# Interleaving of the first two output-projection pairs with the tail of both attention mixers on TensorE

A Trainium2 kernel in raw Bass, reviewed for correctness before it was run.

## The reference

~~~python
import math
import jax, jax.numpy as jnp
from jax import lax
import numpy as np
D_MODEL = 1024
BATCH = 1
SEQ = 512
DEPTH = 2
CHUNK = 64
N_MIXERS = 3
N_FOX = len(range(0, DEPTH, N_MIXERS))
N_SWA = len(range(1, DEPTH, N_MIXERS))
N_RWKV = len(range(2, DEPTH, N_MIXERS))
HEAD_DIM = 64
FOX_HEADS = D_MODEL // HEAD_DIM
FOX_QBLOCK = 128
SWA_Q_HEADS = D_MODEL // HEAD_DIM
SWA_GROUP = 8
SWA_KV_HEADS = SWA_Q_HEADS // SWA_GROUP
SWA_WINDOW = 128
SWA_BAND = SWA_WINDOW // CHUNK
SWA_QKV = (SWA_Q_HEADS + 2 * SWA_KV_HEADS) * HEAD_DIM
RWKV_HEADS = D_MODEL // HEAD_DIM
RWKV_DECAY_LORA = 64
RWKV_A_LORA = 64
RWKV_GATE_LORA = 128
RWKV_GN_EPS = 64e-5
D_FF = 2816
RMS_EPS = 1e-6
kernel_name = "hybrid_fox_swa_rwkv7_macaron"
F32 = jnp.float32
def rms_norm(x, g):
    xf = x.astype(F32)
    y = xf * lax.rsqrt(jnp.mean(xf * xf, axis=-1, keepdims=True) + RMS_EPS)
    return (y * g.astype(F32)).astype(x.dtype)
def swiglu(x, w_in, w_out):
    gate, up = jnp.split(x @ w_in, 2, axis=-1)
    return (jax.nn.silu(gate) * up) @ w_out
def fox_mixer(x, w_in, b_f, w_o):
    B, T, D = x.shape
    H, Dh, QB = FOX_HEADS, HEAD_DIM, FOX_QBLOCK
    proj = x @ w_in
    q, k, v, f_logit = jnp.split(proj, [D, 2 * D, 3 * D], axis=-1)
    to_heads = lambda t: t.reshape(B, T, H, Dh).transpose(0, 2, 1, 3)
    q, k, v = to_heads(q), to_heads(k), to_heads(v)
    log_f = jax.nn.log_sigmoid((f_logit + b_f).astype(F32))
    c = jnp.cumsum(log_f, axis=1).transpose(0, 2, 1)
    nb = T // QB
    q_blocks = q.reshape(B, H, nb, QB, Dh).transpose(2, 0, 1, 3, 4)
    c_blocks = c.reshape(B, H, nb, QB).transpose(2, 0, 1, 3)
    q_pos = jnp.arange(T).reshape(nb, QB)
    k_pos = jnp.arange(T)
    scale = HEAD_DIM ** -0.5
    def block(args):
        qb, cb, pb = args
        s = jnp.einsum('bhqd,bhkd->bhqk', qb, k, preferred_element_type=F32) * scale
        s = s + cb[..., None] - c[:, :, None, :]
        s = jnp.where(pb[:, None] >= k_pos[None, :], s, -jnp.inf)
        p = jax.nn.softmax(s, axis=-1)
        return jnp.einsum('bhqk,bhkd->bhqd', p.astype(v.dtype), v)
    o = lax.map(block, (q_blocks, c_blocks, q_pos))
    o = o.transpose(1, 0, 3, 2, 4).reshape(B, T, D)
    return (o @ w_o).astype(x.dtype)
def swa_mixer(x, w_in, b_in, sinks, w_o):
    B, T, D = x.shape
    Hkv, G, Dh = SWA_KV_HEADS, SWA_GROUP, HEAD_DIM
    proj = x @ w_in + b_in
    q, k, v = jnp.split(proj, [SWA_Q_HEADS * Dh, (SWA_Q_HEADS + Hkv) * Dh], axis=-1)
    nc = T // CHUNK
    q = q.reshape(B, nc, CHUNK, Hkv, G, Dh)
    k = k.reshape(B, nc, CHUNK, Hkv, Dh)
    v = v.reshape(B, nc, CHUNK, Hkv, Dh)
    def band(t):
        padded = jnp.pad(t, ((0, 0), (SWA_BAND - 1, 0), (0, 0), (0, 0), (0, 0)))
        return jnp.concatenate([padded[:, j:j + nc] for j in range(SWA_BAND)], axis=2)
    kb, vb = band(k), band(v)
    key_chunk = (jnp.arange(nc)[:, None] + (jnp.arange(SWA_BAND * CHUNK) // CHUNK)[None, :]
                 - (SWA_BAND - 1))
    valid = (key_chunk >= 0)[None, :, None, None, None, :]
    s = jnp.einsum('bnqhgd,bnkhd->bnhgqk', q, kb, preferred_element_type=F32) * (Dh ** -0.5)
    s = jnp.where(valid, s, -jnp.inf)
    sink = sinks.astype(F32).reshape(Hkv, G)[None, None, :, :, None, None]
    m = jnp.maximum(jnp.max(s, axis=-1, keepdims=True), sink)
    p = jnp.exp(s - m)
    p = p / (jnp.sum(p, axis=-1, keepdims=True) + jnp.exp(sink - m))
    o = jnp.einsum('bnhgqk,bnkhd->bnqhgd', p.astype(vb.dtype), vb).reshape(B, T, D)
    return (o @ w_o).astype(x.dtype)
def rwkv7_mixer(x, mu, w_rkv, w0, w1, w2, a0, a1, a2, g1, g2, k_k, k_a, r_k, gn_w, gn_b, w_o):
    B, T, D = x.shape
    H, N = RWKV_HEADS, HEAD_DIM
    xx = jnp.pad(x, ((0, 0), (1, 0), (0, 0)))[:, :-1] - x
    mix = lambda i: x + xx * mu[i]
    xrkv = jnp.stack([mix(0), mix(1), mix(2)])
    r, k, v = jnp.einsum('pbtd,pde->pbte', xrkv, w_rkv)
    xw, xa, xg = mix(3), mix(4), mix(5)
    w_log = -jax.nn.softplus(-(w0 + jnp.tanh(xw @ w1) @ w2).astype(F32)) - 0.5
    decay = jnp.exp(-jnp.exp(w_log))
    a = jax.nn.sigmoid((a0 + (xa @ a1) @ a2).astype(F32))
    g = jax.nn.sigmoid(xg @ g1) @ g2
    r, k, v = r.astype(F32), k.astype(F32), v.astype(F32)
    kk = (k * k_k.astype(F32)).reshape(B, T, H, N)
    kk = kk / jnp.maximum(jnp.sqrt(jnp.sum(kk * kk, axis=-1, keepdims=True)), 1e-12)
    k = k * (1.0 + (a - 1.0) * k_a.astype(F32))
    heads = lambda t: t.reshape(B, T, H, N)
    rh, kh, vh, ah, wh = heads(r), heads(k), heads(v), heads(a), heads(decay)
    a_vec, b_vec = -kk, kk * ah
    to_time = lambda t: jnp.moveaxis(t, 1, 0)
    def step(S, inp):
        rt, wt, kt, vt, at, bt = inp
        sa = jnp.einsum('bhvk,bhk->bhv', S, at)
        S = S * wt[:, :, None, :] + sa[..., None] * bt[:, :, None, :] + vt[..., None] * kt[:, :, None, :]
        return S, jnp.einsum('bhvk,bhk->bhv', S, rt)
    S0 = jnp.zeros((B, H, N, N), F32)
    _, y = lax.scan(step, S0, tuple(to_time(t) for t in (rh, wh, kh, vh, a_vec, b_vec)))
    y = jnp.moveaxis(y, 0, 1)
    mean = jnp.mean(y, axis=-1, keepdims=True)
    var = jnp.mean(jnp.square(y - mean), axis=-1, keepdims=True)
    y = (y - mean) * lax.rsqrt(var + RWKV_GN_EPS)
    y = y * gn_w.astype(F32).reshape(H, N) + gn_b.astype(F32).reshape(H, N)
    y = y + jnp.sum(rh * kh * r_k.astype(F32), axis=-1, keepdims=True) * vh
    y = y.reshape(B, T, D).astype(x.dtype) * g
    return (y @ w_o).astype(x.dtype)
def setup_inputs(seed: int = 0) -> dict:
    key = jax.random.key(seed)
    ks = iter(jax.random.split(key, 32))
    nrm = lambda shape, s: jax.random.normal(next(ks), shape, F32) * s
    uni = lambda shape, lo, hi: jax.random.uniform(next(ks), shape, F32, lo, hi)
    D, H = D_MODEL, FOX_HEADS
    return {
        "x": nrm((BATCH, SEQ, D), 1.0),
        "norm_g": 1.0 + nrm((DEPTH, 3, D), 0.02),
        "ffn_w_in": nrm((DEPTH, 2, D, 2 * D_FF), D ** -0.5),
        "ffn_w_out": nrm((DEPTH, 2, D_FF, D), D_FF ** -0.5),
        "fox_w_in": nrm((N_FOX, D, 3 * D + H), D ** -0.5),
        "fox_b_f": uni((N_FOX, H), 1.0, 4.0),
        "fox_w_o": nrm((N_FOX, D, D), D ** -0.5),
        "swa_w_in": nrm((N_SWA, D, SWA_QKV), D ** -0.5),
        "swa_b_in": nrm((N_SWA, SWA_QKV), 0.02),
        "swa_sinks": nrm((N_SWA, SWA_Q_HEADS), 1.0),
        "swa_w_o": nrm((N_SWA, D, D), D ** -0.5),
        "rwkv_mu": uni((N_RWKV, 6, D), 0.0, 1.0),
        "rwkv_w_rkv": nrm((N_RWKV, 3, D, D), D ** -0.5),
        "rwkv_w0": uni((N_RWKV, D), -6.0, -1.0),
        "rwkv_w1": nrm((N_RWKV, D, RWKV_DECAY_LORA), 0.1 * D ** -0.5),
        "rwkv_w2": nrm((N_RWKV, RWKV_DECAY_LORA, D), 0.1 * RWKV_DECAY_LORA ** -0.5),
        "rwkv_a0": nrm((N_RWKV, D), 0.1),
        "rwkv_a1": nrm((N_RWKV, D, RWKV_A_LORA), D ** -0.5),
        "rwkv_a2": nrm((N_RWKV, RWKV_A_LORA, D), 0.5 * RWKV_A_LORA ** -0.5),
        "rwkv_g1": nrm((N_RWKV, D, RWKV_GATE_LORA), D ** -0.5),
        "rwkv_g2": nrm((N_RWKV, RWKV_GATE_LORA, D), RWKV_GATE_LORA ** -0.5),
        "rwkv_k_k": 0.85 + nrm((N_RWKV, D), 0.05),
        "rwkv_k_a": 1.0 + nrm((N_RWKV, D), 0.05),
        "rwkv_r_k": nrm((N_RWKV, RWKV_HEADS, HEAD_DIM), 0.1),
        "rwkv_gn_w": 1.0 + nrm((N_RWKV, D), 0.02),
        "rwkv_gn_b": nrm((N_RWKV, D), 0.02),
        "rwkv_w_o": nrm((N_RWKV, D, D), D ** -0.5),
        "final_g": 1.0 + nrm((D,), 0.02),
    }
def reference(x, norm_g, ffn_w_in, ffn_w_out, fox_w_in, fox_b_f, fox_w_o,
              swa_w_in, swa_b_in, swa_sinks, swa_w_o,
              rwkv_mu, rwkv_w_rkv, rwkv_w0, rwkv_w1, rwkv_w2, rwkv_a0, rwkv_a1, rwkv_a2,
              rwkv_g1, rwkv_g2, rwkv_k_k, rwkv_k_a, rwkv_r_k, rwkv_gn_w, rwkv_gn_b, rwkv_w_o,
              final_g):
    h = x
    for i in range(DEPTH):
        kind, j = i % N_MIXERS, i // N_MIXERS
        h = h + 0.5 * swiglu(rms_norm(h, norm_g[i, 0]), ffn_w_in[i, 0], ffn_w_out[i, 0])
        u = rms_norm(h, norm_g[i, 1])
        if kind == 0:
            m = fox_mixer(u, fox_w_in[j], fox_b_f[j], fox_w_o[j])
        elif kind == 1:
            m = swa_mixer(u, swa_w_in[j], swa_b_in[j], swa_sinks[j], swa_w_o[j])
        else:
            m = rwkv7_mixer(u, rwkv_mu[j], rwkv_w_rkv[j], rwkv_w0[j], rwkv_w1[j], rwkv_w2[j],
                            rwkv_a0[j], rwkv_a1[j], rwkv_a2[j], rwkv_g1[j], rwkv_g2[j],
                            rwkv_k_k[j], rwkv_k_a[j], rwkv_r_k[j], rwkv_gn_w[j], rwkv_gn_b[j],
                            rwkv_w_o[j])
        h = h + m
        h = h + 0.5 * swiglu(rms_norm(h, norm_g[i, 2]), ffn_w_in[i, 1], ffn_w_out[i, 1])
    return rms_norm(h, final_g)
_drawn_inputs = setup_inputs
def setup_inputs(seed=0):
    import zlib
    import numpy as np
    out = dict(_drawn_inputs(seed))
    spreads = {}
    factors = {'norm_g': 2.794, 'swa_b_in': 3.353, 'swa_sinks': 8.0, 'final_g': 3.119}
    for name, (base, spread) in spreads.items():
        noise = np.random.default_rng([zlib.crc32(name.encode()), seed]).standard_normal(out[name].shape)
        drawn = base * np.exp(spread * noise) if base else spread * noise
        out[name] = __import__('jax').numpy.asarray(drawn.astype(out[name].dtype))
    for name, factor in factors.items():
        out[name] = (out[name] * factor).astype(out[name].dtype)
    return out
~~~

## The kernel before

This version passed the check below.

Parts that the change does not touch are left out, as marked.

~~~python
from contextlib import ExitStack
import numpy as np
import concourse.bass as bass
from concourse import mybir
F32 = mybir.dt.float32
F32R = mybir.dt.float32r
BF16 = mybir.dt.bfloat16
ALU = mybir.AluOpType
ACT = mybir.ActivationFunctionType
AX_X = mybir.AxisListType.X
P = 128
SEQ = 512
D = 1024
DFF = 2816
HEADS = 16
DH = 64
KV_HEADS = 2
TB = SEQ // P
KB = D // P
FB = DFF // P
PAIRS = HEADS // 2
RMS_EPS = 1e-6
QSCALE = DH ** -0.5
MASKED = -1e30
RAW = 4
SPLIT = 2
UNIT = 1024
LOOK = SPLIT
IN_BODIES = FB // 2
IN_UNITS = 4
OUT_KBS = [range(3 * u, 3 * u + 3) for u in range(6)] + [range(18, 20), range(20, 22)]
OUT_COLS = 3 * 256
OUT_BODIES = 2
WO_KBS = [range(0, 4), range(4, 8)]
WARM = 7
FIRST_ORDER = (0, 2, 1, 3)
FIRST_AT = (11264, 10240)
LAST_PAIR = (KB // 2 - 1) * len(OUT_KBS)
FFN_UNITS = IN_BODIES * IN_UNITS + (KB // 2) * len(OUT_KBS)
WO_UNITS = (KB // 2) * len(WO_KBS)
V_UNITS = 8
FOX_UNITS = 1 + V_UNITS + 2 * PAIRS + WO_UNITS
SWA_UNITS = 2 + PAIRS + WO_UNITS
FFN_BASE = [0, FFN_UNITS + FOX_UNITS, 2 * FFN_UNITS + FOX_UNITS, 3 * FFN_UNITS + FOX_UNITS + SWA_UNITS]
MIX_BASE = [FFN_UNITS, 3 * FFN_UNITS + FOX_UNITS]
FOX_BASE, SWA_BASE = MIX_BASE
FOX_KEYS = [(i + 1) * P for i in range(TB)]
FOX_BANK = [2, 2, 3, 4]
FOX_BANK_AT = [0, P, 0, 0]
FOX_P_AT = [sum(FOX_KEYS[:i]) for i in range(TB)]
CHUNK = 64
CHUNKS = SEQ // CHUNK
HALF = CHUNKS // 2
GROUP_PAIRS = PAIRS // KV_HEADS
ORDER = (3, 2, 0, 1)
def build(nc, x, gains, ffn_in, ffn_out, mix_w, fox_b, swa_bq, swa_bk, swa_bv, sinks, y):
    ctx = ExitStack()
    with ctx:
        def sb(name, shape, dt=F32):
            return ctx.enter_context(nc.sbuf_tensor(name, shape, dt))
        def sem(name):
            return ctx.enter_context(nc.semaphore(name))
# ... lines 63 to 67 left out
        V_AT, O_AT, PT_AT, K_AT, Q_AT = 0, 4096, 8192, 9216, 10240
        FOX_Q_AT = [[9216, 9216], [9728, 10240]]
        FOX_K_AT = [10752, 11264]
# ... lines 71 to 109 left out
        bank = [ctx.enter_context(nc.psum_tensor(f"bank{b}", [P, 512], F32)) for b in range(8)]
# ... lines 111 to 154 left out
        zeroed = sem("zeroed")
        qk_scaled = sem("qk_scaled")
        qk_hi_ready = sem("qk_hi_ready")
        qk_copied = sem("qk_copied")
# ... lines 159 to 169 left out
        o_hi_ready = sem("o_hi_ready")
        o_ready = sem("o_ready")
        w_v_scaled = sem("w_v_scaled")
        w_v_biased = sem("w_v_biased")
# ... lines 174 to 180 left out
        w_k_ready = sem("w_k_ready")
        w_q_scaled = sem("w_q_scaled")
        w_q_hi_ready = sem("w_q_hi_ready")
        w_q_copied = sem("w_q_copied")
# ... lines 185 to 197 left out
        w_o_hi_ready = sem("w_o_hi_ready")
        w_o_ready = sem("w_o_ready")
        y_turned = sem("y_turned")
        y_scaled_dve = sem("y_scaled_dve")
# ... lines 202 to 226 left out
        VS_AT = V_AT + SEQ
# ... lines 228 to 346 left out
        def _(pe):
# ... lines 348 to 467 left out
            def out_pair(n, m, ready, per_pair):
                for k, kbs in enumerate(WO_KBS):
                    at = n + len(WO_KBS) * m + k
                    for q, kb in enumerate(kbs):
# ... lines 472 to 480 left out
                        if q == len(kbs) - 1:
                            mm.then_inc(unit_used, 1)
                        yield
            def first_out_pairs(n, order, free, ready, per_pair, scores_read):
                pair_0, pair_1 = (out_pair(n, m, ready, per_pair) for m in range(2))
                pe.wait_ge(*free)
                for k, m in enumerate(order):
                    if m and 1 not in order[:k]:
                        pe.wait_ge(*scores_read)
                    next(pair_1 if m else pair_0)
                    yield
                next(pair_1)
                for _ in pair_0:
# ... lines 494 to 511 left out
                            pe.wait_ge(h_ready, 8 * nn + 4 * i + 2 * mp - 2)
                        if final_wait is not None:
                            if r == len(kbs) - 2:
                                pe.wait_ge(a_ready, final_wait)
                        for q, kb in enumerate(kbs[k]):
                            for c in range(2):
                                a = q * 256 + c * P
                                mm = products(bank[4 + 2 * mp + c][:, :],
                                              [(w(slot, a, a + P), wide(at + kb * SEQ, at + (kb + 1) * SEQ))],
                                              kb == 0, kb == kbs[-1][-1])
                        mm.then_inc(unit_used, 1)
                if last:
                    body(0)
                    body(1, len(kbs))
                    last_pair(base + LAST_PAIR, nn, kbs)
                else:
                    with pe.Fori(0, OUT_BODIES) as i:
                        body(i)
            def last_tile(kbs, k, kb, c, side, out):
                a = (kb - kbs[k][0]) * 256 + c * P
                hi, lo = last_pair_part(w_hi, u_hi, k, a, a + P), last_pair_part(w_lo, u_lo, k, a, a + P)
                at = kb * SEQ + 256 * side
                return products(out, [((hi, lo), wide(at, at + 256))], kb == 0, kb == FB - 1)
            def side_sums(side, t, part):
                tokens = slice((2 * side + t) * P, (2 * side + t + 1) * P)
                src = acc[:, tokens] if part == 0 else sq[:, part - 1, tokens]
                return pe.matmul(bank[6 + t][:, 0:2], src, ones[:, 0:2], start=part == 0, stop=part == 2)
            def turn_y(side, t, m):
                tokens = slice(m * SEQ + (2 * side + t) * P, m * SEQ + (2 * side + t + 1) * P)
                src = h[:, tokens] if m < 6 else y_scaled_in[:, m - 6, 256 * side + t * P:256 * side + (t + 1) * P]
                return pe.transpose(bank[2 * t + m // 4][:, m % 4 * P:(m % 4 + 1) * P], src, ident[:, :])
            def last_pair(base, nn, kbs):
                pe.wait_ge(h_ready, 8 * nn + 4)
                for k in range(len(kbs)):
                    pe.wait_ge(w_ready, base + k + 1)
                    for kb in kbs[k]:
                        for c in range(2):
                            mm = last_tile(kbs, k, kb, c, 0, bank[6 + c][:, 0:256])
                mm.then_inc(last_done, 1)
                pe.wait_ge(h_ready, 8 * nn + 6)
                for c in range(2):
                    for k in range(len(kbs)):
                        for kb in kbs[k]:
                            mm = last_tile(kbs, k, kb, c, 1, bank[4 + c][:, 256:512])
                            if c == 0 and kb == 8:
                                pe.wait_ge(acc_ready, 9 * 5 + 7)
                                pe.wait_ge(h_ready, 8 * nn + 8)
                                pe.wait_ge(sq_ready, 8 * 5 + 8)
                                for t in range(2):
                                    for part in range(3):
                                        sums = side_sums(0, t, part)
                                sums.then_inc(tok_sum, 1)
                            if c == 0 and kb == 13:
                                pe.wait_ge(u_hi_ready, 8 * 6 + 6)
                                pe.wait_ge(last_scaled, 2)
                                for t in range(2):
                                    for m in range(KB):
                                        turned_y = turn_y(0, t, m)
                                        if m % 4 == 3:
                                            turned_y.then_inc(y_turned, 1)
                            if c == 1 and kb == 8:
                                pe.wait_ge(y_scaled_dve, 2)
                                pe.wait_ge(y_scaled_act, 2)
                                for t in range(2):
                                    for m in range(4):
                                        turned_y = turn_y(1, t, m)
                                    turned_y.then_inc(y_turned, 1)
                            if c == 1 and kb == 14:
                                for t in range(2):
                                    for m in range(4, 6):
                                        turn_y(1, t, m)
                                pe.wait_ge(last_scaled, 3)
                                for t in range(2):
                                    turn_y(1, t, 6)
                                pe.wait_ge(ms_ready, 7)
                                pe.wait_ge(sq_ready, 8 * 5 + 9)
                                for t in range(2):
                                    for part in range(2):
                                        side_sums(1, t, part)
                    mm.then_inc(last_done, 1)
                pe.wait_ge(sq_ready, 8 * 5 + 10)
                for t in range(2):
                    sums = side_sums(1, t, 2)
                sums.then_inc(tok_sum, 1)
                pe.wait_ge(last_scaled, 4)
                for t in range(2):
                    turn_y(1, t, 7).then_inc(y_turned, 1)
            def project(n, b, free_at):
                for kb in range(KB):
                    if kb == 0:
                        pe.wait_ge(w_ready, n + 1)
                        if free_at is not None:
                            pe.wait_ge(*free_at)
                    mm = products(bank[b][:, :], [(w(n % SPLIT, kb * P, (kb + 1) * P), u(kb))],
                                  kb == 0, kb == KB - 1)
                    if kb == KB - 1:
                        mm.then_inc(unit_used, 1)
                    yield
            def fox(nn):
                n = FOX_BASE
                for k in range(V_UNITS):
                    pe.wait_ge(w_ready, n + 1)
                    if k == 0:
                        pe.wait_ge(u_ready, 8 * nn + 2)
                    if k == V_UNITS // 2:
                        pe.wait_ge(row_ready, nn + 1)
                        pe.wait_ge(f_chain, 1)
                    for t in range(TB):
                        for q in range(2):
                            kb = 2 * (k % 4) + q
                            mm = products(bank[4 * (k // 4) + t][:, :],
                                          [(u_tokens(kb, t), w(n % SPLIT, q * 512, (q + 1) * 512))],
                                          kb == 0, kb == KB - 1)
                    mm.then_inc(unit_used, 1)
                    n += 1
                    if k == 0:
                        pe.wait_ge(w_ready, n + 1)
                        for kb in range(KB):
                            pe.wait_ge(u_ready, 8 * nn + kb + 1)
                            mm = products(bank[4][0:HEADS, :], [(w(n % SPLIT, kb * HEADS, (kb + 1) * HEADS), u(kb))],
                                          kb == 0, kb == KB - 1)
                        mm.then_inc(unit_used, 1)
                        n += 1
                        token_sums(nn, 5)
                    if k == 1:
                        row_sums(nn)
                    if k == V_UNITS // 2:
                        for m in range(2):
                            for _ in project(n, m, (v_ready, m + 1)):
                                pass
                            n += 1
                def score(t, i):
                    par, j = t % 2, t // 2
                    q_at = FOX_Q_AT[par][j % 2] + i * P
                    k_at = FOX_K_AT[par]
                    nk = FOX_KEYS[i]
                    out = bank[FOX_BANK[i]][:, FOX_BANK_AT[i]:FOX_BANK_AT[i] + nk]
                    for k, part in enumerate((wide_hi, wide_lo)):
                        pe.matmul(out, part[:, q_at:q_at + P], part[:, k_at:k_at + nk], start=k == 0, stop=False)
                    pe.matmul(out[:, nk - P:nk], ident_bf[:, :], causal[:, :],
                              start=False, stop=True).then_inc(scored, 1)
                def turn(t, kb):
                    at = TB * t + kb
                    if kb == 0:
                        pe.wait_ge(p_ready, t + 1)
                    pe.wait_ge(*((pt_ready, at - 1) if at >= 2 else (v_ready, 2 * TB)))
                    for k, i in enumerate(range(kb, TB)):
                        a = FOX_P_AT[i] + kb * P
                        mm = pe.transpose(bank[5 + at % 2][:, k * P:(k + 1) * P], prob[t % 2][:, a:a + P],
                                          ident[:, :])
                    mm.then_inc(turned, 1)
                def value(t, kb):
                    at = TB * t + kb
                    pe.wait_ge(pt_ready, at + 1)
                    if kb == 0:
                        pe.wait_ge(*((o_ready, t) if t else (v_ready, 2 * TB)))
                    v_at = V_AT + kb * D + t * DH
                    p_at = PT_AT + (at % 2) * SEQ
                    cols = SEQ - kb * P
                    products(bank[7][0:DH, kb * P:SEQ],
                             [(wide(v_at, v_at + DH), wide(p_at, p_at + cols))], kb == 0, kb == TB - 1)\
                        .then_inc(pv_done, 1)
                def fillers(n):
                    for m in range(2, 2 * PAIRS):
                        yield from project(n + m - 2, m % 2, (qk_scaled, m - 1))
                    yield from first_out_pairs(n + 2 * PAIRS - 2, [0] * 7 + [1], (qk_scaled, 2 * PAIRS), o_ready, 2,
                                               (expd, TB * HEADS))
                fill = fillers(n)
                n += 2 * PAIRS - 2 + len(WO_KBS)
                AHEAD = 3
                for _ in range(AHEAD):
                    next(fill)
                for t in range(HEADS + 1):
                    j = t // 2
                    steps = ["f", "f"]
                    if t < HEADS:
                        steps += [("s", 3), "f", ("s", 2), "f"]
                    if t:
                        steps += [("t", 0), "f"]
                    if t < HEADS:
                        steps += [("s", 0), ("s", 1)]
                    if t:
                        steps += [("t", 1), "f", ("v", 0), ("t", 2), "f", ("v", 1), ("t", 3), "f", ("v", 2)]
                    steps += ["f"] * (KB - steps.count("f"))
                    if t:
                        steps += [("v", 3)]
                    allowed = {HEADS - 3: range(KB - AHEAD), HEADS - 2: (0, 3, 6), HEADS - 1: (0, 3, 6),
                               HEADS: (0, 4)}.get(t, range(KB))
                    fillers = 0
                    for s in steps:
                        if s == "f":
                            if fillers in allowed:
                                next(fill, None)
                            fillers += 1
                        elif s[0] == "s":
                            if s[1] == 3:
                                if t == 0:
                                    pe.wait_ge(decay_placed, 1)
                                    pe.wait_ge(v_ready, TB + 1)
                                pe.wait_ge(picked, t + 1)
                                pe.wait_ge(qk_copied, 2 * j + 2)
                                pe.wait_ge(qk_ready, 2 * j + 2)
                            if t:
                                pe.wait_ge(expd, TB * t)
                            score(t, s[1])
                        elif s[0] == "t":
                            turn(t - 1, s[1])
                        else:
                            value(t - 1, s[1])
                mixer_out_stage(n - len(WO_KBS), nn + 1, fill, o_ready, 2)
            def window(nn):
                n = SWA_BASE
                k_steps, v_steps = project(n, 1, None), project(n + 1, 2, None)
                n += 2
                for steps, first, last in ((k_steps, 0, 6), (v_steps, 0, 6), (k_steps, 6, 8), (v_steps, 6, 8)):
                    for kb in range(first, last):
                        pe.wait_ge(u_ready, 8 * nn + kb + 1)
                        if kb < KB - 1:
                            next(steps)
                        else:
                            for _ in steps:
                                pass
                token_sums(nn, 5)
                def score(j, half):
                    if j:
                        pe.wait_ge(w_expd, CHUNKS * (j - 1) + HALF * (half + 1))
                    for n in range(HALF * half, HALF * (half + 1)):
                        out = bank[2 + half][:, (n % HALF) * P:(n % HALF + 1) * P]
                        k_at = K_AT + j // GROUP_PAIRS * SEQ + max(0, n - 1) * CHUNK
                        q_at = Q_AT + ((j % 2) * CHUNKS + n) * P
                        for k, part in enumerate((wide_hi, wide_lo)):
                            mm = pe.matmul(out, part[:, q_at:q_at + P], wide_hi[:, k_at:k_at + P],
                                           start=k == 0, stop=k == 1 and n > 0)
                        if n == 0:
                            mm = pe.matmul(out[:, CHUNK:P], ident_bf[:, :], all_masked[:, :],
                                           start=False, stop=True)
                    mm.then_inc(w_scored, 1)
                def turn(j, half):
                    pe.wait_ge(w_p_ready, j + 1)
                    if j:
                        pe.wait_ge(w_pt_ready, 2 * (j - 1) + half + 1)
                    for k in range(HALF):
                        a = (HALF * half + k) * P
                        mm = pe.transpose(bank[4 + half][:, k * P:(k + 1) * P], wprob[j % 2][:, a:a + P], ident[:, :])
                    mm.then_inc(w_turned, 1)
                def value(j, half):
                    pe.wait_ge(w_pt_ready, 2 * j + half + 1)
                    if j == 0:
                        pe.wait_ge(v_moved, 1)
                    if j:
                        pe.wait_ge(w_o_ready, 2 * (j - 1) + half + 1)
                    for n in range(HALF * half, HALF * (half + 1)):
                        v_at = V_AT + n // 2 * P if n % 2 or n == 0 else VS_AT + (n // 2 - 1) * P
                        v_at += j // GROUP_PAIRS * DH
                        p_at = PT_AT + half * SEQ + (n % HALF) * P
                        mm = products(bank[6 + half][0:DH, (n % HALF) * P:(n % HALF + 1) * P],
                                      [(wide(v_at, v_at + DH), wide(p_at, p_at + P))], True, True)
                    mm.then_inc(w_pv_done, 1)
                def fillers(n):
                    for j in range(PAIRS):
                        free_at = (w_q_scaled, j - 1) if j > 1 else (w_k_scaled, 1) if j else None
                        yield from project(n + j, j % 2, free_at)
                    yield from first_out_pairs(n + PAIRS, [0] * 6 + [1, 0], (w_q_scaled, PAIRS), w_o_ready, 2,
                                               (w_expd, CHUNKS * PAIRS))
                fill = fillers(n)
                n += PAIRS + len(WO_KBS)
                def f(steps):
                    for _ in range(steps):
                        next(fill, None)
                f(5)
                row_sums(nn)
                f(KB + 2)
                for j in range(PAIRS + 1):
                    before, after_0, after_1, between, end = {PAIRS - 2: (1, 0, 0, 1, 2), PAIRS - 1: (1, 1, 0, 0, 1),
                                                              PAIRS: (0, 0, 1, 1, 0)}.get(j, (1, 0, 3, 2, 2))
                    f(before)
                    if j < PAIRS:
                        if j == 0:
                            pe.wait_ge(zeroed, 1)
                        if j % GROUP_PAIRS == 0:
                            pe.wait_ge(w_k_ready, j // GROUP_PAIRS + 1)
                        pe.wait_ge(w_q_copied, j + 1)
                        pe.wait_ge(w_q_ready, j + 1)
                        score(j, 0)
                    if j == 0:
                        pe.wait_ge(w_v_biased, 1)
                        for t in range(TB):
                            mm = pe.transpose(bank[7][:, t * P:(t + 1) * P], sq[:, 0, t * P:(t + 1) * P], ident[:, :])
                        mm.then_inc(w_v_turned, 1)
                    f(after_0)
                    if j:
                        turn(j - 1, 0)
                    if j < PAIRS:
                        score(j, 1)
                    f(after_1)
                    if j:
                        turn(j - 1, 1)
                        value(j - 1, 0)
                    f(between)
                    if j:
                        value(j - 1, 1)
                    f(end)
                mixer_out_stage(n - len(WO_KBS), nn + 1, fill, w_o_ready, 2)
            ffn(0, 0)
            fox(1)
            ffn(1, 2)
            ffn(2, 3)
            window(4)
            ffn(3, 5)
        @block.scalar
        def _(act):
            act.dma_start(gain[:, :], gains).then_inc(gain_loaded, 16)
            def split_hi(r, base, cols, count):
                act.wait_ge(raw_loaded[(base + r) % RAW], count)
                slot = (base + r) % SPLIT
                act.activation(w_hi[:, slot, 0:cols], raw[:, (base + r) % RAW, 0:cols], ACT.Copy)\
                   .then_inc(w_hi_ready, 1)
            def split_next(used, base, r, turn_of, cols=UNIT):
                act.wait_ge(unit_used, used)
                q = r + LOOK
                split_hi(q, base, cols, 16 * (turn_of + (base + q) // RAW + 1))
            def scaled_block(nn, i4, r):
                m_at = (i4 + r) * SEQ
                if nn == 6:
                    act.wait_ge(sq_ready, 8 * (nn - 1) + i4 + r + 1)
                act.wait_ge(h_ready, 8 * nn + i4 + r + 1)
                act.activation(dyn(u_hi if nn < 6 else h, m_at), dyn(h, m_at), ACT.Copy,
                               scale=gain[:, bass.ds(8 * nn + i4 + r, 1)]).then_inc(u_hi_ready, 1)
            def square(i4, r):
                act.activation(sq[:, r % 2, :], dyn(h, (i4 + r) * SEQ), ACT.Square).then_inc(sq_ready, 1)
            def post_pair(nn, i4, r):
                for c in range(2):
                    act.wait_ge(acc_ready, 9 * (nn - 1) + i4 + r + c)
                    if nn < 6:
                        scaled_block(nn, i4, r + c)
                    else:
                        act.wait_ge(h_ready, 8 * nn + i4 + r + c + 1)
                    square(i4, r + c)
                if nn == 6:
                    for c in range(2):
                        scaled_block(nn, i4, r + c)
            def first_hi(n, a, b, loaded, done):
                act.wait_ge(loaded, 16)
                act.activation(first_unit(w_hi, wide_hi, n, a, b), raw[:, n, a:b], ACT.Copy).then_inc(done, 1)
            def first_u_hi(m):
                act.wait_ge(x_turned, m + 1)
                act.activation(blk(u_hi, m), bank[4 + m % 4][:, :], ACT.Copy, scale=gain[:, m:m + 1])\
                   .then_inc(u_hi_ready, 1)
            def square_x(t):
                rows = scratch.rearrange("p (g t c) -> p g t c", t=TB, c=256)[:, :, t, :]
                act.activation(rows, rows, ACT.Square, accum_out=x_sum[:, 0, t:t + 1])
                act.activation(x_piece(3)[:, t, :], x_piece(3)[:, t, :], ACT.Square, accum_out=x_sum[:, 1, t:t + 1])\
                   .then_inc(x_squared, 1)
            first_hi(0, 0, 512, raw_begun, begun_hi)
            act.wait_ge(gain_loaded, 16)
            first_u_hi(0)
            first_hi(0, 512, UNIT, raw_loaded[0], w_hi_ready)
            first_u_hi(1)
            for n in range(1, IN_UNITS):
                first_hi(n, 0, UNIT, raw_loaded[n], w_hi_ready)
                for m in (2 * n, 2 * n + 1):
                    first_u_hi(m)
            act.wait_ge(x_turned, KB)
            for t in range(TB):
                square_x(t)
            def row_copy(nn):
                act.wait_ge(row_sum, nn + 1)
                act.activation(rstd_row[:, :], bank[5][:, :], ACT.Copy).then_inc(row_ready, 1)
            def ffn(f, nn, last):
                base = FFN_BASE[f]
                def in_body(i):
                    for r in range(IN_UNITS):
                        if f == 0 and type(i) is int:
                            if r < SPLIT:
                                continue
                            split_next(r + LOOK - IN_UNITS + 1, base, r, i)
                        else:
                            split_next(base + 4 * i + r + 1, base, r, i)
                        if type(i) is int and r == 2:
                            row_copy(nn)
                        if r == 2:
                            for c in range(2):
                                act.wait_ge(gate_scaled, FB * f + 2 * i + c + 1)
                                act.activation(silu_buf[:, c * SEQ:(c + 1) * SEQ],
                                               g_scaled_buf[:, c * SEQ:(c + 1) * SEQ], ACT.Silu)\
                                   .then_inc(silu_ready, 1)
                        if r == 3:
                            for c in range(2):
                                act.wait_ge(prod_ready, FB * f + 2 * i + c + 1)
                                act.activation(dyn(wide_hi, 2 * SEQ * i + c * SEQ),
                                               up_buf[:, c * SEQ:(c + 1) * SEQ], ACT.Copy)\
                                   .then_inc(a_hi_ready, 1)
                in_body(0)
                with act.Fori(1, IN_BODIES) as i:
                    in_body(i)
                out_stage(base + IN_BODIES * IN_UNITS, nn + 1, OUT_KBS, OUT_COLS, last)
            def out_stage(base, nn, kbs, cols, last=False, first_split=False):
                units = 2 * len(kbs)
                def body(i, count=units):
                    for r in range(count):
                        if first_split and i == 0 and r == 0:
                            continue
                        if last and i == OUT_BODIES - 1 and r + LOOK >= count:
                            last_hi(base, r + LOOK - count)
                            if r == count - 1:
                                for k in range(2, 5):
                                    last_hi(base, k)
                        else:
                            split_next(base + units * i + r + 1, base, r, units // RAW * i,
                                       cols if r + LOOK < units else UNIT)
                        if r % len(kbs) == len(kbs) - 1:
                            post_pair(nn, 4 * i, 2 * (r // len(kbs)))
                if last:
                    body(0)
                    body(1, len(kbs))
                    for k in range(5, len(kbs)):
                        last_hi(base, k)
                    return
                if first_split:
                    for i in range(OUT_BODIES):
                        body(i)
                else:
                    with act.Fori(0, OUT_BODIES) as i:
                        body(i)
            def last_hi(base, k):
                n = base + LAST_PAIR + k
                used = {5: base + LAST_PAIR - 1, 6: base + LAST_PAIR, 7: base + LAST_PAIR}.get(k, base)
                cols = len(OUT_KBS[k]) * 256
                act.wait_ge(unit_used, used)
                act.wait_ge(raw_loaded[n % RAW], 16 * (n // RAW + 1))
                act.activation(last_pair_part(w_hi, u_hi, k, 0, cols), raw[:, n % RAW, 0:cols], ACT.Copy)\
                   .then_inc(w_hi_ready, 1)
            def last_square(n, c, side):
                tokens = slice(256 * side, 256 * side + 256)
                act.wait_ge(h_ready, 8 * 6 + n)
                if side == 0:
                    act.wait_ge(acc_ready, 9 * 5 + 6 + c)
                act.activation(sq[:, c, tokens], blk(h, 6 + c)[:, tokens], ACT.Square).then_inc(sq_ready, 1)
            def last_scale(t):
                act.wait_ge(rstd_ready, 7 + t // 2)
# ... lines 952 to 957 left out
            def project_hi(count, j, is_q):
                act.wait_ge(qk_scaled, count)
                for par in range(2):
                    own = slice(64 * par, 64 * par + 64)
# ... lines 962 to 1060 left out
            def window_q_hi(j):
                act.wait_ge(w_q_scaled, j + 1)
                for par in range(2):
                    own = slice(64 * par, 64 * par + 64)
# ... lines 1065 to 1169 left out
        def _(dve):
# ... lines 1171 to 1347 left out
            def fox(nn):
# ... lines 1349 to 1365 left out
                def project_scaled(n, is_q, count):
# ... lines 1367 to 1370 left out
                    if is_q:
                        dve.scalar_tensor_tensor(out=scaled, in0=bank[0][:, :], scalar=QSCALE, in1=rstd_row[:, :],
                                                 op0=ALU.mult, op1=ALU.mult).then_inc(qk_scaled, 1)
                    else:
                        dve.tensor_tensor(scaled, bank[1][:, :], rstd_row[:, :], ALU.mult).then_inc(qk_scaled, 1)
                def project_lo(count, j, is_q):
                    dve.wait_ge(qk_hi_ready, count)
# ... lines 1378 to 1411 left out
                for t in range(HEADS + 1):
# ... lines 1413 to 1452 left out
                    if t:
# ... lines 1454 to 1457 left out
                        dve.tensor_tensor(wide_lo[rows, a:a + SEQ], bank[7][0:DH, :], f32(wide_hi[rows, a:a + SEQ]),
                                          ALU.subtract).then_inc(o_ready, 1)
                    if j + 1 < PAIRS or t == HEADS - 1:
                        step(n)
# ... lines 1462 to 1487 left out
            def window(nn):
# ... lines 1489 to 1496 left out
                def project_scaled(n, j):
# ... lines 1498 to 1501 left out
                    dve.scalar_tensor_tensor(out=scaled, in0=bank[j % 2][:, :], scalar=QSCALE, in1=rstd_row[:, :],
                                             op0=ALU.mult, op1=ALU.mult).then_inc(w_q_scaled, 1)
                dve.tensor_tensor(sq[:, 1, :], bank[1][:, :], rstd_row[:, :], ALU.mult).then_inc(w_k_scaled, 1)
                project_scaled(n, 0)
# ... lines 1506 to 1512 left out
                for j in range(PAIRS + 1):
# ... lines 1514 to 1528 left out
                    def o_lo(j, half):
                        a = O_AT + j * SEQ + half * HALF * CHUNK
                        dve.wait_ge(w_o_hi_ready, 2 * j + half + 1)
                        for par in range(2):
                            rows = slice(64 * par, 64 * par + 64)
                            last = dve.tensor_tensor(chunks(wide_lo[rows, a:a + HALF * CHUNK]),
                                                     pair_output(bank[6 + half], par),
                                                     chunks(f32(wide_hi[rows, a:a + HALF * CHUNK])), ALU.subtract)
                        last.then_inc(w_o_ready, 1)
                    if j < PAIRS:
                        row_max(0)
# ... lines 1540 to 1632 left out
def kernel(**inputs):
    import concourse.bacc as bacc
    from concourse.bass_utils import run_bass_kernel_spmd
    nc = bacc.Bacc("TRN2", target_bir_lowering=False, num_devices=1)
    arrays = {k: np.ascontiguousarray(v) for k, v in lay_out(inputs).items()}
    args = {k: nc.dram_tensor(k + "_dram", v.shape, mybir.dt.from_np(v.dtype), kind="ExternalInput").ap()
            for k, v in arrays.items()}
    y = nc.dram_tensor("y_dram", (SEQ, D), F32, kind="ExternalOutput").ap()
# ... lines 1641 to 1644 left out
~~~

## The change

The change gives TensorE more independent work while the last head (FoX) or last head pair (sliding window) is being transposed and multiplied by V. It issues three steps of the second output-projection pair inside that tail instead of one. The schedules (`allowed` in `fox`, the five-way tuple in `window`) grow by two filler slots each so that the longer order is consumed exactly. The last step of pair 0, which needs the final heads, still comes after them.

~~~diff
--- before.py
+++ after.py
@@ -673,9 +673,9 @@
                         .then_inc(pv_done, 1)
                 def fillers(n):
                     for m in range(2, 2 * PAIRS):
                         yield from project(n + m - 2, m % 2, (qk_scaled, m - 1))
-                    yield from first_out_pairs(n + 2 * PAIRS - 2, [0] * 7 + [1], (qk_scaled, 2 * PAIRS), o_ready, 2,
+                    yield from first_out_pairs(n + 2 * PAIRS - 2, [0] * 7 + [1] * 3, (qk_scaled, 2 * PAIRS), o_ready, 2,
                                                (expd, TB * HEADS))
                 fill = fillers(n)
                 n += 2 * PAIRS - 2 + len(WO_KBS)
                 AHEAD = 3
@@ -695,9 +695,9 @@
                     steps += ["f"] * (KB - steps.count("f"))
                     if t:
                         steps += [("v", 3)]
                     allowed = {HEADS - 3: range(KB - AHEAD), HEADS - 2: (0, 3, 6), HEADS - 1: (0, 3, 6),
-                               HEADS: (0, 4)}.get(t, range(KB))
+                               HEADS: (0, 3, 4, 5)}.get(t, range(KB))
                     fillers = 0
                     for s in steps:
                         if s == "f":
                             if fillers in allowed:
@@ -770,9 +770,9 @@
                 def fillers(n):
                     for j in range(PAIRS):
                         free_at = (w_q_scaled, j - 1) if j > 1 else (w_k_scaled, 1) if j else None
                         yield from project(n + j, j % 2, free_at)
-                    yield from first_out_pairs(n + PAIRS, [0] * 6 + [1, 0], (w_q_scaled, PAIRS), w_o_ready, 2,
+                    yield from first_out_pairs(n + PAIRS, [0] * 6 + [1, 1, 1, 0], (w_q_scaled, PAIRS), w_o_ready, 2,
                                                (w_expd, CHUNKS * PAIRS))
                 fill = fillers(n)
                 n += PAIRS + len(WO_KBS)
                 def f(steps):
@@ -782,9 +782,9 @@
                 row_sums(nn)
                 f(KB + 2)
                 for j in range(PAIRS + 1):
                     before, after_0, after_1, between, end = {PAIRS - 2: (1, 0, 0, 1, 2), PAIRS - 1: (1, 1, 0, 0, 1),
-                                                              PAIRS: (0, 0, 1, 1, 0)}.get(j, (1, 0, 3, 2, 2))
+                                                              PAIRS: (0, 1, 2, 1, 0)}.get(j, (1, 0, 3, 2, 2))
                     f(before)
                     if j < PAIRS:
                         if j == 0:
                             pe.wait_ge(zeroed, 1)
~~~

## The check

The check is the build for the chip, then a run in the instruction-level simulator with its race detector on. The run must end, and the outputs must be finite and agree with the reference within bounds. The ways it can end:

A. it passes
B. a data race: two accesses to the same memory (SBUF, PSUM or DRAM) that nothing orders, a PSUM bank conflict among them
C. a semaphore race: a wait that different increments can meet, or an increment or clear that is not ordered with a wait and can change what the wait sees
D. deadlock or hang: instructions wait on each other for ever, whether the build finds the cycle, the simulator stops, or the run times out
E. NaN or inf turns up in an output or on the way
F. wrong values: finite, but they differ from the reference by more than the check allows
G. a read of memory that was never written or still holds another tile's data, or an access out of bounds
H. the build refuses the kernel: no space, an operand or instruction that the hardware rules do not allow, or a check of the builder such as low-precision accumulation
I. the chip stops the program with an error

## The review, before the run

**Filler counts.**
- FoX projections give 14 × 8 = 112 steps. The loop calls `next(fill)` 3 + 13·8 + 5 + 3 + 3 + 4 = 122 times, which is 112 plus the 10 entries of the new order.
- In the window there are 64 projection steps. The calls are 5 + 10 + 6·8 + 4 + 3 + 4 = 74, again 64 + 10.
- So `mixer_out_stage` receives the generator just after the order is spent, as before.

**PSUM banks.** The first pair-1 step still waits on `scores_read`: (`expd`, 64) in FoX and (`w_expd`, 64) in the window. The exps need the row maxima, so the score banks have been fully read. Pair 0 still waits on `free`. Safe.

**Operands.** Pair 1 at kb 0 to 3 needs only early heads' outputs, complete long before. Safe.

**Deadlock.**
- In FoX, pair 1's first weight unit needs unit n to be used. Pair 0 kb 3 does that at the first filler of t = 15.
- The matching VectorE `step(n)` is in iteration `t == HEADS - 1`, ahead of iteration 16. Moving the wait from filler 4 to filler 3 of t = 16 closes no cycle.
- In the window, pair 1 now starts before `turn(7, 0)`. Its unit is released by pair 0 kb 3 at j = 7. The VectorE step is not shown but should belong to iteration 7. A small doubt remains.

**Weight slots and `unit_used`: the place that deserves least trust.** Call the four units of the first two pairs B, B+1 (pair 0) and B+2, B+3 (pair 1). There are two split slots (`SPLIT = 2`), so B+1 and B+3 share one. `unit_used` is a plain count, and the splitters assume that units finish in numerical order.

`out_pair` increments at the last kb of each unit: `if q == len(kbs) - 1: mm.then_inc(unit_used, 1)`. With `WO_KBS[0] = range(0, 4)`, that is the fourth step of a pair.

The new FoX order gives pair 0 seven steps (kb 0 to 6) and pair 1 three (kb 0 to 2). The code after the order is unchanged: `next(pair_1)` and then `for _ in pair_0:`. That extra `next` is now pair 1's fourth step. It issues kb 3 and increments `unit_used` for B+2. Pair 0 kb 7, the last reader of unit B+1, comes after it.

The count therefore goes as follows:
- Pair 0 kb 3 brings it to B+1.
- Pair 1 kb 3 brings it to B+2, while B+1 is still in use.
- Pair 0 kb 7 brings it to B+3.

On ScalarE, `out_stage` at r = 1 calls `split_next(base + units * i + r + 1, ...)`, which waits for `unit_used >= B+2` and then writes unit B+3 into `w_hi[:, slot, 0:cols]`. That slot is (B+3) % 2, which is B+1's slot. The wait is met by pair 1 kb 3, so the overwrite is unordered against pair 0 kb 7 reading columns 768 to 1023 of the same slot. The VectorE `w_lo` write follows `w_hi` and is exposed in the same way.

Nothing else shown closes it. `raw_loaded` for B+3 can be met early. The `o_ready` wait before kb 7 orders TensorE after the last head's output, and does not order ScalarE after TensorE's read.

Before the change, pair 1 had run only two steps at this point, so no increment was out of order.

The window order `[0] * 6 + [1, 1, 1, 0]` also gives seven and three, followed by the same `next(pair_1)`. The same overlap occurs there.

**Semaphore race.** `unit_used` is incremented only by TensorE, in program order, so each wait has one definite meeting increment. The count is simply met by the wrong unit, which makes this a memory race.

**Numerics and build.** Accumulation order within each bank and all shapes are unchanged. If no race were reported, the hazard could give wrong weights for kb 7.

Chances: A 6%, B 83%, C 3%, D 4%, E 0.5%, F 2%, G 0.5%, H 0.5%, I 0.5%.

Forecast: B

## The result

The version failed with a data race.

~~~text
RaceCondition: Single-core race (core 0)
WRITE(w_hi) without proper synchronization with prior op READ(w_hi) which is PE instruction #2841, but this WRITE is only synchronized with PE instructions through #2839.
Prior Instruction I-2896 :  PE Matmult out=[dt.float32@bank0_set:[[512, 128], [1, 512]]] in=[dt.float32r@wide_lo_set+7680:[[12288, 128], [1, 512]], dt.float32r@w_hi_set+768:[[2048, 128], [1, 128]]] start_tensor_calc=False stop_tensor_calc=False tile_size=(128, 128) tile_position=(0, 0) 
Current Instruction I-7041 : ACT Activation wait:S[raw_loaded0]>=432 out=[dt.float32r@w_hi_set:[[2048, 128], [1, 1024]]] in=[dt.float32@raw_set:[[4096, 128], [1, 1024]], 0, 1, 0] func=ActivationFunctionType.Copy  update:S[w_hi_ready]++1
~~~

## The repair

A later version passed the same check. Against the failing version:

~~~diff
--- before.py
+++ after.py
@@ -668,19 +668,19 @@
                     v_at = V_AT + kb * D + t * DH
                     p_at = PT_AT + (at % 2) * SEQ
                     cols = SEQ - kb * P
                     products(bank[7][0:DH, kb * P:SEQ],
                              [(wide(v_at, v_at + DH), wide(p_at, p_at + cols))], kb == 0, kb == TB - 1)\
                         .then_inc(pv_done, 1)
                 def fillers(n):
                     for m in range(2, 2 * PAIRS):
                         yield from project(n + m - 2, m % 2, (qk_scaled, m - 1))
-                    yield from first_out_pairs(n + 2 * PAIRS - 2, [0] * 7 + [1] * 3, (qk_scaled, 2 * PAIRS), o_ready, 2,
+                    yield from first_out_pairs(n + 2 * PAIRS - 2, [0] * 7 + [1] * 2, (qk_scaled, 2 * PAIRS), o_ready, 2,
                                                (expd, TB * HEADS))
                 fill = fillers(n)
                 n += 2 * PAIRS - 2 + len(WO_KBS)
                 AHEAD = 3
                 for _ in range(AHEAD):
                     next(fill)
                 for t in range(HEADS + 1):
                     j = t // 2
                     steps = ["f", "f"]
@@ -689,20 +689,20 @@
                     if t:
                         steps += [("t", 0), "f"]
                     if t < HEADS:
                         steps += [("s", 0), ("s", 1)]
                     if t:
                         steps += [("t", 1), "f", ("v", 0), ("t", 2), "f", ("v", 1), ("t", 3), "f", ("v", 2)]
                     steps += ["f"] * (KB - steps.count("f"))
                     if t:
                         steps += [("v", 3)]
-                    allowed = {HEADS - 3: range(KB - AHEAD), HEADS - 2: (0, 3, 6), HEADS - 1: (0, 3, 6),
-                               HEADS: (0, 3, 4, 5)}.get(t, range(KB))
+                    allowed = {HEADS - 3: range(KB - AHEAD), HEADS - 2: (0, 5, 7), HEADS - 1: (0, 5, 7),
+                               HEADS: (3, 4, 6)}.get(t, range(KB))
                     fillers = 0
                     for s in steps:
                         if s == "f":
                             if fillers in allowed:
                                 next(fill, None)
                             fillers += 1
                         elif s[0] == "s":
                             if s[1] == 3:
                                 if t == 0:
@@ -765,31 +765,31 @@
                         v_at += j // GROUP_PAIRS * DH
                         p_at = PT_AT + half * SEQ + (n % HALF) * P
                         mm = products(bank[6 + half][0:DH, (n % HALF) * P:(n % HALF + 1) * P],
                                       [(wide(v_at, v_at + DH), wide(p_at, p_at + P))], True, True)
                     mm.then_inc(w_pv_done, 1)
                 def fillers(n):
                     for j in range(PAIRS):
                         free_at = (w_q_scaled, j - 1) if j > 1 else (w_k_scaled, 1) if j else None
                         yield from project(n + j, j % 2, free_at)
-                    yield from first_out_pairs(n + PAIRS, [0] * 6 + [1, 1, 1, 0], (w_q_scaled, PAIRS), w_o_ready, 2,
+                    yield from first_out_pairs(n + PAIRS, [0] * 6 + [1, 1, 0], (w_q_scaled, PAIRS), w_o_ready, 2,
                                                (w_expd, CHUNKS * PAIRS))
                 fill = fillers(n)
                 n += PAIRS + len(WO_KBS)
                 def f(steps):
                     for _ in range(steps):
                         next(fill, None)
                 f(5)
                 row_sums(nn)
                 f(KB + 2)
                 for j in range(PAIRS + 1):
                     before, after_0, after_1, between, end = {PAIRS - 2: (1, 0, 0, 1, 2), PAIRS - 1: (1, 1, 0, 0, 1),
-                                                              PAIRS: (0, 1, 2, 1, 0)}.get(j, (1, 0, 3, 2, 2))
+                                                              PAIRS: (0, 0, 2, 1, 0)}.get(j, (1, 0, 3, 2, 2))
                     f(before)
                     if j < PAIRS:
                         if j == 0:
                             pe.wait_ge(zeroed, 1)
                         if j % GROUP_PAIRS == 0:
                             pe.wait_ge(w_k_ready, j // GROUP_PAIRS + 1)
                         pe.wait_ge(w_q_copied, j + 1)
                         pe.wait_ge(w_q_ready, j + 1)
                         score(j, 0)
~~~

## Which parts matter

Each of these was run through the same check:

- only the part of the repair at lines 677 to 677 (from `yield from first_out_pairs(n + 2 * PAIRS - 2, [0] * 7 + [1] * 3, (qk_s`) of the failing version: deadlocked ("DeadlockException: Deadlock detected! / simulate(): machine quiescent with 36 timeline(s) still parked — deadlock: /   core 0 I-213: parked on SemWait { wait: SyncWait { sync_type: semaphore, id: 120, ant_name: Some("w_ready"), wait_mode: sem_ge_imm, wait_value: Some(105), wait_reg: None }, receive_overhead_ns: 0 }")
- the repair without its part at lines 698 to 699 (from `allowed = {HEADS - 3: range(KB - AHEAD), HEADS - 2: (0, 3, 6), HEADS -`) of the failing version: deadlocked ("DeadlockException: Deadlock detected! / simulate(): machine quiescent with 36 timeline(s) still parked — deadlock: /   core 0 I-213: parked on SemWait { wait: SyncWait { sync_type: semaphore, id: 120, ant_name: Some("w_ready"), wait_mode: sem_ge_imm, wait_value: Some(105), wait_reg: None }, receive_overhead_ns: 0 }")
- the repair without its part at lines 786 to 786 (from `PAIRS: (0, 1, 2, 1, 0)}.get(j, (1, 0, 3, 2, 2))`) of the failing version: deadlocked ("DeadlockException: Deadlock detected! / simulate(): machine quiescent with 38 timeline(s) still parked — deadlock: /   core 0 I-10112: parked on SemWait { wait: SyncWait { sync_type: semaphore, id: 193, ant_name: Some("w_o_hi_ready"), wait_mode: sem_ge_imm, wait_value: Some(16), wait_reg: None }, receive_overhead_ns: 7 }")
- only the part of the repair at lines 698 to 699 (from `allowed = {HEADS - 3: range(KB - AHEAD), HEADS - 2: (0, 3, 6), HEADS -`) of the failing version: failed with a data race, as before
- only the part of the repair at lines 774 to 774 (from `yield from first_out_pairs(n + PAIRS, [0] * 6 + [1, 1, 1, 0], (w_q_sca`) of the failing version: failed with a data race, as before
- only the part of the repair at lines 786 to 786 (from `PAIRS: (0, 1, 2, 1, 0)}.get(j, (1, 0, 3, 2, 2))`) of the failing version: failed with a data race, as before

## Why

**The fault.** Two longer orders, `[0] * 7 + [1] * 3` in FoX and `[0] * 6 + [1, 1, 1, 0]` in the window, each give pair 1 three steps. The unchanged tail of `first_out_pairs` then runs `next(pair_1)` before `for _ in pair_0:`. That makes it pair 1's fourth step, kb 3, which is the last of `WO_KBS[0] = range(0, 4)`, so `mm.then_inc(unit_used, 1)` fires. Pair 0 kb 7 has not been issued yet.

**The numbers.**
- `OUT_KBS` has 6 + 2 = 8 entries, so `FFN_UNITS` is 44 + 32 = 76, and FoX's output units begin at 76 + 1 + 8 + 16 = 101.
- Pair 0 uses units 101 and 102, and pair 1 uses 103 and 104. With `SPLIT = 2`, units 102 and 104 share slot 0.
- Pair 0 kb 3 brings `unit_used` to 102. Pair 1 kb 3 brings it to 103 while unit 102 is still needed. Pair 0 kb 7 brings it to 104.
- In ScalarE's `out_stage`, r = 1 waits for `base + units * i + r + 1` = 103 and then writes unit 104 into slot 0.

**The report.**
- `raw_loaded0>=432` is 16 × (104 // 4 + 1), which is unit 104.
- The write covers 1024 columns from `w_hi` offset 0, which is slot 0.
- The read at `wide_lo_set+7680` is `O_AT` 4096 + 7 × 512, which is kb 7. `w_hi_set+768` is its weight block in slot 0.
- "Only synchronized with PE instructions through #2839" fits pair 1 kb 3 as the increment that released the write. What #2840 is, the report does not say.

**The repair.** With `[1] * 2` the extra `next(pair_1)` is kb 2, which increments nothing. Pair 0 kb 7 then makes the 103rd increment, so the wait means again that slot 0 is free. This is a cure: the missing order is restored.

`allowed` must change with it. FoX has 112 projection steps; 3 + 104 + 5 + 3 + 3 + 3 = 121 calls match 112 + 9. With the old 122 calls, the surplus call falls at filler 5 of t = 16. It enters pair 0 kb 7, which needs the last head's `o_ready`. In TensorE's order that comes before `value(15, 2)` and `value(15, 3)`, which `o_ready` needs. TensorE therefore waits for VectorE, whose subtract waits for values TensorE has yet to issue. The `o_ready` wait itself is in left-out lines and is inferred from the arguments. Both runs that shorten the FoX order without `allowed` deadlock. Their parked `w_ready` wait of 105 agrees: unit 104 is never split, because `unit_used` stays at 102.

The window pair of lines works the same way. Without line 786 there are 74 calls for 64 + 9 entries. Pair 0 kb 7 is then issued before `value(7, 1)`, and the run shows a waiter on `w_o_hi_ready` 16, the last half of pair 7.

**What the runs decide.** Lines 698–699, 774 or 786 alone leave the race as it was. Line 677 alone removes the race report, but the run deadlocks. FoX needs 677 together with 698–699.

**Not settled.** FoX fails first, so no run isolates the window race. It follows from the same arithmetic (units 271 to 274, slot 0 shared by 272 and 274), not run. No run tried the new filler positions, such as `(0, 5, 7)`, with the old number of calls, so what the positions add is not settled. By the code the number of calls matters, and each call has to stay clear of a wait that later TensorE work must meet, such as kb 7's.

## On a chip

Probably yes: ScalarE could replace slot 0 with unit 104's weights while TensorE has still to read kb 7 of unit 102, giving wrong sums and no error. This rests on the code and on the Trainium skill's "Trainium Architecture — The Big Picture", which says the engines order only through semaphores and that unsynchronised access to the same memory is a real hazard. The report lists the read as the earlier access, so no run shows wrong data.

## The review in hindsight

The review named both the letter and the cause. The deciding step was to follow the unchanged line after the order: "That extra `next` is now pair 1's fourth step. It issues kb 3 and increments `unit_used` for B+2." It then put that count beside ScalarE's `split_next` wait and the two-slot sharing. The report confirms the predicted pair of accesses: unit B+3 written into the slot with nothing ordering the write after kb 7 of B+1, which reads columns from 768.

Two things could have been firmer. The units were left as B to B+3; with `OUT_KBS` counted as eight entries they are 101 to 104, which would have predicted the `raw_loaded0` value of 432. The statement that "The same overlap occurs there" for the window is sound arithmetic, but no run reached it.

The filler counts were right and turned out to matter: the three partial repairs that deadlock are those whose first fault is one call more than the order has entries.

## What to carry to other kernels

When steps of two work streams are interleaved more deeply and both increment one plain counting semaphore, list the increments in the new issue order and check that each count a consumer waits for still means the buffer it frees. Include the unchanged code that runs after the edited list, since it may now perform the step that carries an increment. When a generator is consumed by a fixed schedule, count calls against entries: here, in three of the partial repairs, one surplus call pulled a wait ahead of the work that satisfies it and deadlocked the kernel.
